# A change to a kernel

A Trainium2 kernel in raw Bass. Each change is traced through the code before it is run; then its result is given, and at the end why.

## The inputs

From the reference program:

~~~python
D_MODEL = 1024
BATCH = 1
SEQ = 512
DEPTH = 2
DEC_BATCH = 8
DEC_SEQ = 1
PAST_LEN = 4096
PAGE_SIZE = 128
N_MIXERS = 2
N_A_LAYERS = (DEPTH + 1) // 2
N_B_LAYERS = DEPTH // 2
D_CONV = D_MODEL
CONV_A_W = 3
D_RNN = D_MODEL
N_RG_BLOCKS = 8
RG_BLOCK = D_RNN // N_RG_BLOCKS
CONV_B_W = 4
RG_C = 8.0
N_GROUPS = 4
EXP_PER_GROUP = 8
N_EXPERTS = N_GROUPS * EXP_PER_GROUP
TOP_K = 2
D_EXPERT = 512
MOE_BLOCK = 128
ALPHA = (2.0 * DEPTH) ** 0.25
BETA = (8.0 * DEPTH) ** -0.25
LN_EPS = 1e-5
kernel_name = "hybrid_shortconv_rglru_hmoe_step"
~~~

The reference program's inputs, by name, type and shape:

~~~text
x_prompt: float32 [1, 512, 1024]
x_sample: float32 [8, 1, 1024]
state_conv_a: float32 [1, 8, 2, 1024]
state_conv_b: float32 [1, 8, 3, 1024]
state_h: float32 [1, 8, 1024]
a_w_in: float32 [1, 1024, 3072]
a_conv_w: float32 [1, 3, 1024]
a_w_out: float32 [1, 1024, 1024]
b_w_in: float32 [1, 1024, 2048]
b_conv_w: float32 [1, 4, 1024]
b_conv_b: float32 [1, 1024]
b_gate_a_w: float32 [1, 8, 128, 128]
b_gate_a_b: float32 [1, 1024]
b_gate_x_w: float32 [1, 8, 128, 128]
b_gate_x_b: float32 [1, 1024]
b_lambda: float32 [1, 1024]
b_w_out: float32 [1, 1024, 1024]
ln1_g: float32 [2, 1024]
ln1_b: float32 [2, 1024]
ln2_g: float32 [2, 1024]
ln2_b: float32 [2, 1024]
moe_w_group: float32 [2, 1024, 4]
moe_w_expert: float32 [2, 1024, 32]
moe_w_gate: float32 [2, 32, 1024, 512]
moe_w_up: float32 [2, 32, 1024, 512]
moe_w_down: float32 [2, 32, 512, 1024]
~~~

## The kernel

This version passes the check below. Parts that the changes do not touch are left out, as marked.

~~~python
from contextlib import ExitStack
import concourse.bass as bass
from concourse import mybir
F32 = mybir.dt.float32
BF16 = mybir.dt.bfloat16
I32 = mybir.dt.int32
ALU = mybir.AluOpType
ACT = mybir.ActivationFunctionType
AX = mybir.AxisListType.X
P = 128
D = 1024
KT = D // P
# ... lines 13 to 15 left out
TT = 104
NT = T // TT
LAST = SEQ - (NT - 1) * TT
HALF = T // 2
DEPTH = 2
# ... lines 21 to 25 left out
GROUPS = 4
EPG = 8
NE = GROUPS * EPG
TOPK = 2
FE = 512
FT = FE // P
FH = FE // 2
ROWS = 64
CAP = ROWS
Q = ROWS // 2
OVER = T * TOPK // CAP
# ... lines 37 to 41 left out
NOROW = 4096
# ... lines 43 to 51 left out
R_GA = R_BB + 1
R_GX = R_GA + 1
# ... lines 54 to 65 left out
IN_BUFS = 2
SUMS, TURN_END, SPREAD = 3, 4, 5
# ... lines 68 to 72 left out
WARM = 12
PAIR = (0, 1, 2, 1, 2, 0, 1, 2)
NC = GROUPS + NE
END = NE - 1
# ... lines 77 to 101 left out
def build(nc, a, outs):
    y_prompt, y_sample, na_p, na_s, nb_p, nb_s, nh_p, nh_s = outs
    with ExitStack() as ctx:
        def sb(name, shape, dt=F32):
            return ctx.enter_context(nc.sbuf_tensor(name, shape, dt))
        def sem(name):
            return ctx.enter_context(nc.semaphore(name))
# ... lines 109 to 116 left out
        C = sb("C", [P, NT * D + TT])
# ... lines 118 to 120 left out
        gb = sb("gb", [P, 2 * DEPTH, KT])
        ident = sb("ident", [P, P])
# ... lines 123 to 125 left out
        before = sb("before", [TT, TT], BF16)
        ones = sb("ones", [TT, TT], BF16)
        iota = sb("iota", [TT, NBLK], BF16)
        slotno = sb("slotno", [TT, ROWS], BF16)
# ... lines 130 to 141 left out
        ps = ctx.enter_context(nc.psum_tensor("ps", [P, 8, 512], F32))
# ... lines 143 to 149 left out
        xk = [C[:TT, i * D:(i + 1) * D] for i in range(NT)]
# ... lines 151 to 173 left out
        gl, el = lg[:, :, :GROUPS], lg[:, :, GROUPS:]
        gsh = route([TT, NT, GROUPS])
        ohg = route([TT, NT, GROUPS])
        elm = route([TT, NT, NE])
        key = route([TT, NT, NE])
        gex = key[:, :, :GROUPS]
        oh = route([TT, TOPK, NT, NE])
        s5 = route([TT, 16, NT])
        ohtok = route([TT, TOPK, NT, NE])
# ... lines 183 to 186 left out
        s10 = route([TT, 12, TOPK * NT])
        rowhot = route([TT, TOPK * NT, CAP])
        rowover = route([TT, TOPK * NT, CAP])
        blkhot = route([TT, TOPK * NT, OVER])
        big8 = route([TT, NE, MAXQ])
        prod = route([TT, TOPK, NT * NE])
        ohdest = ohtok
        cmpq = big8.rearrange("p a b -> p (a b)")[:, :TOPK * NT * MAXQ].rearrange("p (c q) -> p c q", q=MAXQ)
        hotend = prod.rearrange("p k n -> p (k n)").rearrange("p (i s) -> p i s", i=NT)
        endT = Bt[:, 2 * D:2 * D + T]
        blkdest = big8.rearrange("p a b -> p (a b)")[:, :TOPK * NT * OVER].rearrange("p (c o) -> p c o", o=OVER)
# ... lines 198 to 203 stand in the diff
        scaled_ident = Bt[:TT, 2 * D + T:2 * D + T + 9 * TT].rearrange("p (c t) -> p c t", c=9)
        last_ident = C[:TT, NT * D:NT * D + TT]
        def spare(n):
            return ring[:, 2 + n // 2, W3 + (n % 2) * KH * P:W3 + (n % 2 + 1) * KH * P]
        def weight_part(c, j, k):
            w = ring[:, ring_slot(c), :W3].rearrange("p (k j q) -> p k j q", k=KT, j=3)
            return w[:, k * KH:(k + 1) * KH, j, :]
        def sum_part(u, n):
            return spare(3 * (u % 2) + n).rearrange("p (k q) -> p k q", k=KH)
        def token_part(k, hf):
            return xT[:, k * KH:(k + 1) * KH, hf * HALF:(hf + 1) * HALF]
        pieces = ([C[:, 6 * T + n * HALF:6 * T + (n + 1) * HALF] for n in range(6)]
# ... lines 216 to 221 stand in the diff
        yo = [A[:, 3 * D + KT * ROWS:4 * D], Bt[:, 7 * 512:8 * 512], A[:, 2 * D + 512:3 * D]]
        x_in = sems("x_in", NT)
        row_in = sem("row_in")
        wr_in = sem("wr_in")
        pool_c = sem("pool_c")
# ... lines 227 to 235 left out
        L = range(DEPTH)
# ... lines 237 to 264 left out
        xn_done = sem("xn_done")
        x1_out = sem("x1_out")
        mean_ok = sem("mean_ok")
        dev_ok = sem("dev_ok")
        sq2_ok = sem("sq2_ok")
        turned1 = sem("turned1")
        turned2 = sem("turned2")
# ... lines 272 to 278 stand in the diff
        x_done = sem("x_done")
# ... lines 280 to 291 stand in the diff
        over_done = [sem(f"over_done{l}") for l in L]
        gath = [sem(f"gath{l}_{j}") for l in L for j in range(IN_BUFS)]
        t_mm = [sem(f"t_mm{l}") for l in L]
        t_sb = [sem(f"t_sb{l}") for l in L]
        gu_mm = [sem(f"gu_mm{l}") for l in L]
# ... lines 297 to 306 left out
        v_tmm = [sem(f"v_tmm{l}") for l in L]
        v_tsb = [sem(f"v_tsb{l}") for l in L]
# ... lines 309 to 343 left out
        def _(sp):
# ... lines 345 to 347 left out
            def expert(l, pos, e):
                for u, w in enumerate((gates, ups, downs)):
                    s = ring_slot(pos + u)
                    if pos + u - RING == POS_EXP[l]:
                        half = KT * FE // 2
                        sp.wait_ge(freed, freed_after(POS_EXP[l]) - 1)
                        sp.dma_start(ring[:, s, :half], w[l][e][:, :half]).then_inc(loaded[s], 16)
                        room(pos + u)
                        sp.dma_start(ring[:, s, half:], w[l][e][:, half:]).then_inc(loaded[s], 16)
# ... lines 357 to 360 left out
            def input_piece0(c, j, done):
                out = ring[:, ring_slot(c), :W3].rearrange("p (k j q) -> p k j q", k=KT, j=3)
                sp.dma_start(out[:, :, j, :], w_in0[:, :, j, c, :]).then_inc(done, 16)
# ... lines 364 to 384 left out
            for l in L:
# ... lines 386 to 400 left out
                for u in range(U_OUT):
# ... lines 402 to 404 left out
                    if l == 0 and u == 1:
                        sp.wait_ge(zero_ok, 1)
                        for i in range(NT + 1):
                            n_ = TT if i < NT else P - TT
                            sp.dma_start(rows_dram[i * TT:i * TT + n_].rearrange("t k (h n) -> t (k h) n", h=2),
                                         zeros[:n_].unsqueeze(1).broadcast_to([n_, 2 * TOPK, 512])).then_inc(zero_out, 16)
# ... lines 411 to 418 left out
                n_over = sp.value_load(over_i[0:1, OVER:OVER + 1], min_val=0, max_val=OVER)
                with sp.If(n_over > 0):
                    sp.wait_ge(y_mm[l], END)
# ... lines 422 to 432 left out
            sp.dma_start(y_sample[:, 0, :], xk[NT - 1][LAST:]).then_inc(final_out, 16)
        @block.gpsimd
        def _(pool):
            n = [0]
            def step(ins):
                n[0] += 1
                ins.then_inc(pool_c, 1)
                pool.wait_ge(pool_c, n[0])
# ... lines 441 to 447 left out
            pool.memset(ones[:, :], 1.0).then_inc(consts, 1)
# ... lines 449 to 463 left out
            pool.iota(destid[:, :, :], pattern=[[2, TOPK], [4 * TT, NT]], base=-NODEST, channel_multiplier=4,
# ... lines 465 to 468 left out
            for l in L:
                pool.wait_ge(var_ok, l + 1 + l * NT)
                pool.tensor_tensor(stat[:, 3, :], stat[:, 2, :], half_neg[:, :], ALU.pow).then_inc(rstd_ok, 1)
                for i in range(1, NT, 2):
                    pool.wait_ge(xn_done, 2 * NT * l + i + 1)
                    pool.dma_start(x1_dram[l][i * TT:(i + 1) * TT, :], xk[i]).then_inc(x1_out, 16)
# ... lines 475 to 478 left out
                def gather(e):
                    if e >= IN_BUFS:
                        pool.wait_ge(t_mm[l], e - IN_BUFS + 2)
                    pool.indirect_dma_start(
                        out=xg[e % IN_BUFS], out_offset=None, in_=x1_dram[l],
                        in_offset=bass.IndirectOffsetOnAxis(ap=idx[:, e:e + 1], axis=0),
                        bounds_check=T - 1, oob_is_err=False,
                    ).then_inc(gath[IN_BUFS * l + e % IN_BUFS], 16)
                def scatter(rows, where, done):
                    pool.indirect_dma_start(
                        out=half_rows, out_offset=bass.IndirectOffsetOnAxis(ap=where, axis=0),
# ... lines 490 to 496 stand in the diff
                        pool.wait_ge(zero_out, 16 * (NT + 1))
                    if e > OUT_BUFS:
                        d = e - OUT_BUFS - 1
                        pool.wait_ge(y_act[l], d + 1)
                        scatter(yo[d % OUT_BUFS], dest[:, d:d + 1], y_out[d % OUT_BUFS])
                pool.wait_ge(idx_ok[l], 3)
                n_over = pool.value_load(over_i[0:1, OVER:OVER + 1], min_val=0, max_val=OVER)
                with pool.If(n_over > 0):
                    pool.wait_ge(t_mm[l], END + 1)
# ... lines 506 to 508 left out
                    with pool.Fori(0, n_over) as o:
# ... lines 510 to 513 left out
                        pool.indirect_dma_start(
                            out=xg[0], out_offset=None, in_=x1_dram[l],
# ... lines 516 to 529 left out
        def _(pe):
# ... lines 531 to 542 left out
            def turn_tile(x, banks):
                xv = x.rearrange("r (k p) -> r k p", k=KT)
# ... lines 545 to 548 left out
            def warm(n, bank=3):
                for _ in range(n):
                    pe.matmul(ps[:, bank, :P], ident[:, :], ident[:, :], start=True, stop=True)
# ... lines 552 to 609 left out
            EARLY = KT - 2
            def out_part(l, m, lo, hi, free=False):
                for hf in range(2):
                    for k in range(lo, hi):
# ... lines 614 to 617 left out
                        if free and hf == 0 and k == lo:
                            mm.then_inc(freed, free)
                return mm
            for l in L:
# ... lines 622 to 656 left out
                def logits(m, free=0):
# ... lines 658 to 660 left out
                    for hf in range(2):
                        mm = pe.matmul(ps[:NC + 2, 6 + hf, :HALF], wr[:, m, :], xT[:, m, hf * HALF:(hf + 1) * HALF],
                                       start=(m == 0), stop=False)
                        if free and hf == 0:
                            mm.then_inc(freed, free)
                def turn_token(i):
                    if i >= 3:
                        pe.wait_ge(xn_done, 2 * NT * l + i - 2)
                    for m in range(KT):
                        mm = pe.transpose(ps[:TT, 2 * (i % 3) + m // 4, (m % 4) * P:(m % 4 + 1) * P],
                                          xT[:, m, i * TT:(i + 1) * TT], ident[:, :])
                    mm.then_inc(turned1, 1)
# ... lines 673 to 679 left out
                if l == 1:
# ... lines 681 to 684 left out
                    out_part(l, 2, 0, EARLY, free=1)
# ... lines 686 to 689 left out
                for m in range(KT):
# ... lines 691 to 696 left out
                    done = ((EARLY, 0, 0), (KT - 1, KT - 1, KT - 1))[l]
                    if m == FT:
                        pe.wait_ge(loaded[ring_slot(POS_OUT[l] + 1)], load_target(POS_OUT[l] + 1))
                    out_part(l, m, done[m] if m < 3 else 0, KT, free=int(m == FT)).then_inc(out_mm, 1)
                    if m >= 1:
                        logits(m - 1, free=(1 if m == KT - 1 else 0))
# ... lines 703 to 710 left out
                turn_token(0)
                pe.wait_ge(lt_dve, l + 1)
                pe.wait_ge(lt_act, l + 1)
                for i in range(NT):
                    pe.transpose(ps[:TT, 6, i * (NC + 2):(i + 1) * (NC + 2)], lT[:, i * TT:(i + 1) * TT],
# ... lines 716 to 723 stand in the diff
                for j in range(NT):
                    mm = pe.matmul(ps[:TT, 7, (j + 1) * NE:(NT + 1) * NE].rearrange("p (i e) -> p i e", e=NE), ones[:, :],
# ... lines 726 to 739 stand in the diff
                            cols = slice(h * Q, (h + 1) * Q) if width == Q else slice(0, ROWS)
                            mm = pe.matmul(ps[h * ROWS:h * ROWS + width, 5, at:at + n_], hot[:, c, cols], rhs(c),
                                           start=(c == 0), stop=(c == TOPK * NT - 1))
                    return mm
                def destinations():
                    pe.wait_ge(hot_ok, 4 * l + 3)
                    sums(64, NE, rowhot, ROWS, lambda c: ohdest[:, c // NT, c % NT, :]).then_inc(idx_mm, 1)
                def overflow_rows():
# ... lines 748 to 765 stand in the diff
                            mm = pe.matmul(ps[hf * ROWS:(hf + 1) * ROWS, 3, u * FH:(u + 1) * FH],
                                           xgT[:, k, :], ring[:, slot, col:col + FH],
                                           start=(k == 0), stop=(k == KT - 1))
                            if free and (k, hf) in (((KT // 2 - 1, 1) if first else (0, 0)), (KT - 1, 1)):
                                mm.then_inc(freed, 1)
                    return mm
                spare = [ring_slot(POS_EXP[l] + 3 * (END - 1) + u) for u in range(3)]
                def spread_norm(q, g, b):
                    for n_, (r, h, bank) in enumerate(((g, 0, 5), (g, 1, 6), (b, 0, 7), (b, 1, 5))):
                        if n_ == 3:
                            pe.wait_ge(bc_ok, 4 * q + 1)
                        for k in range(4):
                            mm = pe.matmul(ps[:TT, bank, k * P:(k + 1) * P],
                                           feat[:, 4 * h + k, r:r + 1].broadcast_to([P, TT]), ident[:, :],
                                           start=True, stop=True)
                        mm.then_inc(bc_mm, 1)
                def turn_hidden(done, free=False):
                    gv = gated.rearrange("r (p k) -> r k p", k=2)
                    for c in range(2):
                        mm = pe.transpose(ps[:, 4, c * P:(c + 1) * P], gv[:, c, :], ident[:, :])
                        if free and c == 0:
                            mm.then_inc(freed, 1)
                    mm.then_inc(done, 1)
                def down(slot, done):
                    for m in range(FT):
                        at = (m % 2) * P + (m // 2) * ROWS
                        for nh in range(2):
                            mm = pe.matmul(ps[nh * ROWS:(nh + 1) * ROWS, 2, :], hidT[:, at:at + ROWS],
                                           ring[:, slot, m * D + nh * 512:m * D + (nh + 1) * 512],
                                           start=(m == 0), stop=(m == FT - 1))
                    mm.then_inc(done, 1)
                def expert(e, more=True, sums_too=False):
                    pos = POS_EXP[l] + 3 * e
                    slots = [ring_slot(pos + u) for u in range(3)]
                    if e > 0:
                        pe.wait_ge(t_sb[l], e + 2)
                    pe.wait_ge(loaded[slots[0]], load_target(pos))
# ... lines 803 to 811 stand in the diff
                        overflow_rows()
                    pe.wait_ge(hid_ok[l], e + 1)
                    turn_hidden(h_mm[l], not more)
                    pe.wait_ge(loaded[slots[2]], load_target(pos + 2))
                    pe.wait_ge(h_sb[l], e + 1)
                    pe.wait_ge(y_act[l], e)
                    down(slots[2], y_mm[l])
                def turn_end():
                    pe.wait_ge(end_ok, l + 1)
                    for i in range(NT):
                        for h in range(2):
# ... lines 823 to 832 stand in the diff
                        turn_end()
                    if e == SPREAD:
                        pe.wait_ge(endT_ok, l + 1)
                        spread_norm(l, R_G1 + l, R_B1 + l)
                    if l == 1 and e == END - 1:
# ... lines 838 to 840 left out
                n_over = pe.value_load(over_i[0:1, OVER:OVER + 1], min_val=0, max_val=OVER)
                with pe.If(n_over > 0):
                    pe.wait_ge(y_act[l], END)
                    pe.wait_ge(t_sb[l], NE + 1)
                    pe.matmul(ps[:ROWS, 3, :ROWS], ident[:, :ROWS], ident[:, :ROWS], start=True,
                              stop=True).then_inc(v_y[l], 1)
                    with pe.Fori(0, n_over) as o:
                        pe.wait_ge(v_gath[l], o * 16 + 16)
                        pe.matmul(ps[:ROWS, 3, :ROWS], ident[:, :ROWS], ident[:, :ROWS], start=True, stop=True)
                        turn_rows(xg[0], v_tmm[l])
                        pe.wait_ge(v_tsb[l], o + 1)
                        pe.wait_ge(v_load[l], o * 48 + 48)
                        project(0, spare[0], False)
                        project(1, spare[1], False).then_inc(v_gu[l], 1)
# ... lines 855 to 859 left out
                    turn_rows(xg[END % IN_BUFS], v_tmm[l])
                    pe.wait_ge(v_tsb[l], n_over + 1)
                pe.nop()
                expert(END, more=False)
# ... lines 864 to 886 left out
                for i in range(NT):
# ... lines 888 to 891 left out
                    if l == 0:
# ... lines 893 to 895 left out
                        pe.wait_ge(xn_done, NT + i + 1)
# ... lines 897 to 899 left out
                        turn_tile(xk[i], TURN_BANKS[i % 2]).then_inc(turned2, 1)
# ... lines 901 to 906 left out
        def _(act):
            n = [0]
            def step(ins):
                n[0] += 1
                ins.then_inc(act_c, 1)
                act.wait_ge(act_c, n[0])
# ... lines 913 to 928 left out
            for n_, i in enumerate(FIRST_ORDER):
                act.wait_ge(setup_mm, n_ + 1)
                act.activation(xT[:, 4:8, i * TT:(i + 1) * TT],
                               ps[:, FIRST_BANK[i] + 1, :4 * TT].rearrange("p (k t) -> p k t", k=4),
                               ACT.Copy).then_inc(setup_act, 1)
            act.wait_ge(lam_ok, 1)
            act.activation(spx[:, 2, :], spx[:, 1, :], ACT.Exp, scale=-1.0).then_inc(lam_ok, 1)
            def halves(v):
# ... lines 937 to 939 left out
            for c in range(2):
                act.wait_ge(mm_in[0], c + 1)
                act.activation(halves(tmp[c]), banks(c), ACT.Copy).then_inc(ev_a[0], 1)
# ... lines 943 to 954 left out
            for l in L:
                if l == 1:
                    def recurrence_gates(c):
# ... lines 958 to 960 left out
                        act.activation(halves(tmp[2]), banks(2), ACT.Sigmoid,
                                       bias=feat[:, c, R_GA:R_GA + 1]).then_inc(sig_ok, 1)
                        act.wait_ge(mm_gate, 2 * c + 2)
                        act.activation(halves(tmp[3]), banks(3), ACT.Sigmoid,
                                       bias=feat[:, c, R_GX:R_GX + 1]).then_inc(sig_ok, 1)
                        act.wait_ge(sig_ok, 2 * c + 2)
                        act.activation(tmp[4], tmp[2], ACT.Exp, scale=spx[:, 0, c:c + 1]).then_inc(decay_ok, 1)
                        act.activation(tmp[5], tmp[2], ACT.Tanh, scale=spx[:, 0, c:c + 1]).then_inc(decay_ok, 1)
                        act.wait_ge(gelu_in, c + 1)
                        act.activation(tmp[8], tmp[8], ACT.Tanh, scale=GELU_C).then_inc(gelu_ok, 1)
# ... lines 971 to 973 left out
                    for c in range(KT):
                        act.wait_ge(mm_in[1], 2 * c + 1)
                        act.wait_ge(xc_done, c) if c >= 1 else act.wait_ge(pad_ok, 2)
                        act.activation(pad[:, WB - 1:].rearrange("p (a b) -> p a b", a=2), banks(0),
                                       ACT.Copy).then_inc(ev_a[1], 1)
# ... lines 979 to 981 left out
                        act.activation(halves(tmp[c % 2]), banks(1), ACT.Copy).then_inc(ev_b[1], 1)
# ... lines 983 to 985 left out
                def norm_rows(q, scale):
                    for n_, (out, h, bank) in enumerate(((gain, 0, 5), (gain, 1, 6), (shift, 0, 7), (shift, 1, 5))):
                        act.wait_ge(bc_mm, 4 * q + n_ + 1)
                        act.activation(out[:, h * 512:(h + 1) * 512], ps[:TT, bank, :], ACT.Copy,
                                       scale=scale).then_inc(bc_ok, 1)
# ... lines 991 to 1000 left out
                act.activation(new_rows[:n_new].rearrange("r (a b) -> r a b", a=2), ps[:n_new, 0:2, :],
                               ACT.Copy).then_inc(st_sb, 1)
# ... lines 1003 to 1014 left out
                act.activation(lT[:, HALF:], ps[:NC + 2, 7, :HALF], ACT.Copy).then_inc(lt_act, 1)
                def store(i):
                    act.wait_ge(xn_done, 2 * NT * l + i + 1)
                    act.dma_start(x1_dram[l][i * TT:(i + 1) * TT, :], xk[i]).then_inc(row_in, 16)
                act.wait_ge(norm_ok, l + 1 + l * NT)
                for i in range(NT):
                    act.wait_ge(turned1, NT * l + i + 1)
                    if i == NT - 1:
                        act.wait_ge(state_out, 16 * (4, 8)[l])
                    act.activation(xk[i].rearrange("r (a b) -> r a b", a=2), ps[:TT, 2 * (i % 3):2 * (i % 3) + 2, :],
                                   ACT.Identity, bias=stat[:, 4, i:i + 1], scale=stat[:, 3, i:i + 1]).then_inc(xn_done, 1)
# ... lines 1026 to 1035 stand in the diff
                    act.wait_ge(hid_ok[l], e)
                    act.activation(gated, ps[:, 3, :FH], ACT.Silu).then_inc(silu_ok[l], 1)
                    act.wait_ge(y_mm[l], e + 1)
                    j = e % OUT_BUFS
                    if e >= OUT_BUFS:
                        act.wait_ge(y_out[j], rows_target(l, j, e // OUT_BUFS))
                    act.activation(yo[j], ps[:, 2, :], ACT.Copy).then_inc(y_act[l], 1)
                for e in range(END):
# ... lines 1044 to 1047 left out
                    if l == 1 and e == END - 1:
                        norm_rows(DEPTH, 1.0)
                act.wait_ge(idx_ok[l], 3)
                n_over = act.value_load(over_i[0:1, OVER:OVER + 1], min_val=0, max_val=OVER)
                with act.If(n_over > 0):
                    all_rows_out(act, l)
                    with act.Fori(0, n_over) as o:
# ... lines 1055 to 1057 left out
                        act.activation(yo[0], ps[:, 2, :], ACT.Copy).then_inc(v_ya[l], 1)
                        act.wait_ge(v_out[l], o * 16 + 16)
                act.nop()
                expert(END)
                def spread(i):
                    act.wait_ge(mean_ok, NT * l + i + 1)
                    act.activation(picks[l][i][:, 0, :], xk[i], ACT.Square, bias=stat[:, 5, i:i + 1], scale=1.0 / 32,
                                   accum_out=stat[:, 6, i:i + 1]).then_inc(sq2_ok, 1)
                def normal(i):
                    act.wait_ge(norm_ok, l + 1 + l * NT + i + 1)
                    act.activation(xk[i], xk[i], ACT.Identity, bias=stat[:, 4, i:i + 1],
                                   scale=stat[:, 3, i:i + 1]).then_inc(xn_done, 1)
                def into_xT(i):
                    act.wait_ge(turned2, i + 1)
                    for k in range(4, KT):
                        mm = act.activation(xT[:, k, i * TT:(i + 1) * TT],
                                            ps[:, TURN_BANKS[i % 2][1], (k - 4) * TT:(k - 3) * TT], ACT.Identity,
                                            bias=feat[:, k, R_B2:R_B2 + 1], scale=feat[:, k, R_G2:R_G2 + 1])
                    mm.then_inc(xT_act, 1)
                def result(i):
                    rows = prompt_rows(i)
                    act.wait_ge(x_done2, i + 1)
                    act.dma_start(y_prompt[0, i * TT:i * TT + rows, :], xk[i][:rows]).then_inc(final_out, 16)
# ... lines 1081 to 1091 left out
        def _(dve):
            n = [0]
            def step(ins):
                n[0] += 1
                ins.then_inc(dve_c, 1)
                dve.wait_ge(dve_c, n[0])
            def tsc(out, x, s1, op, s2=None, op1=None):
                return dve.tensor_scalar(out, x, s1, s2, op, op1) if op1 else dve.tensor_scalar(out, x, s1, None, op)
            tt, stt = dve.tensor_tensor, dve.scalar_tensor_tensor
            for nh in range(2):
                dve.memset(dest_base[nh * ROWS:(nh + 1) * ROWS, :], float(NODEST + nh)).then_inc(consts, 1)
# ... lines 1103 to 1106 left out
            def token_sums():
                dve.wait_ge(setup_dve, NT)
                dve.wait_ge(setup_act, NT)
                for k in range(KH):
# ... lines 1111 to 1115 left out
                    ins = tt(t4, b[1][0], t2, ALU.subtract)
                ins.then_inc(setup_dve, 1)
            def weight_sums(u):
# ... lines 1119 to 1129 left out
                tt(s4, a12, s2, ALU.subtract).then_inc(setup_dve, 1)
# ... lines 1131 to 1168 left out
            def halves(v):
# ... lines 1170 to 1181 left out
            def add_parts(u):
# ... lines 1183 to 1189 left out
                def added(ready, dst, x, y_):
                    dve.wait_ge(mm_in[0], PLAIN + 7 * u + ready)
# ... lines 1192 to 1213 left out
            for l in L:
                if l == 1:
                    R, I, DEC_A, TH, G1 = tmp[2], tmp[3], tmp[4], tmp[5], tmp[8]
                    dve.wait_ge(xn_done, 2 * NT)
                    dve.wait_ge(turned2, NT)
                    dve.memset(pad[:, :WB - 1], 0.0).then_inc(pad_ok, 1)
                    def conv(c):
# ... lines 1221 to 1229 left out
                        stt(x, pad[:, WB - 1:], tap(R_WB + 3, c), G1, ALU.mult, ALU.add).then_inc(xc_done, 1)
                        dve.wait_ge(xc_done, c + 1)
                    def recurrence(c):
# ... lines 1233 to 1243 left out
                        stt(R, R, -1.0, TH, ALU.add, ALU.mult).then_inc(sq_in, 1)
# ... lines 1245 to 1252 left out
                        stt(hT[:, c, :], G1, 0.5, TH, ALU.mult, ALU.mult).then_inc(h_done[1], 1)
# ... lines 1254 to 1265 left out
                for m in range(KT):
                    dve.wait_ge(out_mm, KT * l + m + 1)
                    stt(halves(xT[:, m, :]), halves(xT[:, m, :]), ALPHA, banks(PAIR[m]), ALU.mult, ALU.add).then_inc(zT_done, 1)
                    if m == 0:
# ... lines 1270 to 1276 left out
                        step(dve.tensor_reduce(csum[:, 1, :], wb.rearrange("p k c -> p c k"), AX, ALU.add))
# ... lines 1278 to 1283 left out
                def by_token(v):
                    return v.unsqueeze(2).broadcast_to([TT, NT, NC])
                def by_logit(c):
                    return ps[:TT, 6, 200 + c * NC:200 + (c + 1) * NC].unsqueeze(1).broadcast_to([TT, NT, NC])
                raw = ps[:TT, 6, :NT * (NC + 2)].rearrange("p (i c) -> p i c", i=NT)
                step(tsc(stat[:, 0, :], raw[:, :, NC], 1.0 / D, ALU.mult))
                step(tt(stat[:, 1, :], stat[:, 0, :], stat[:, 0, :], ALU.mult))
                step(stt(stat[:, 2, :], raw[:, :, NC + 1], 1.0 / D, stat[:, 1, :], ALU.mult, ALU.subtract))
                tsc(stat[:, 2, :], stat[:, 2, :], 0.0, ALU.max, LN_EPS, ALU.add).then_inc(var_ok, 1)
                step(tt(lgm, by_token(stat[:, 0, :]), by_logit(0), ALU.mult))
                step(tt(lg, raw[:, :, :NC], lgm, ALU.subtract))
                dve.wait_ge(rstd_ok, l + 1 + l * NT)
                stt(stat[:, 4, :], stat[:, 0, :], -1.0, stat[:, 3, :], ALU.mult, ALU.mult).then_inc(norm_ok, 1)
                step(tt(lg, lg, by_token(stat[:, 3, :]), ALU.mult))
                step(tt(lg, lg, by_logit(1), ALU.add))
                def v5(k):
                    return s5[:, k, :]
                def v10(k):
                    return s10[:, k, :]
                def over(v, n_):
                    return v.unsqueeze(2).broadcast_to([TT, NT, n_])
                def over10(v, n_):
                    return v.unsqueeze(2).broadcast_to([TT, TOPK * NT, n_])
                def ranks(n_):
                    return rev[:, NE - n_:].unsqueeze(1).broadcast_to([TT, NT, n_])
# ... lines 1309 to 1314 stand in the diff
                step(tt(ohg, over(v5(1), GROUPS), ranks(GROUPS), ALU.not_equal))
# ... lines 1316 to 1321 stand in the diff
                    step(tt(key, key, ranks(NE), ALU.mult))
                    step(dve.tensor_reduce(s10[:, 0, k * NT:(k + 1) * NT], key, AX, ALU.max))
                    step(tt(oh[:, k], over(s10[:, 0, k * NT:(k + 1) * NT], NE), ranks(NE), ALU.is_equal))
                    if k == 0:
                        step(stt(elm, oh[:, k], -2.0 * BIG, elm, ALU.mult, ALU.add))
# ... lines 1327 to 1334 stand in the diff
                pv = prod.rearrange("p k (i e) -> p (k i) e", e=NE)
                step(dve.tensor_reduce(v10(1), pv, AX, ALU.add))
                for k in range(TOPK):
                    b = slice(k * NT, (k + 1) * NT)
                    tt(rowhot[:, b, :], over(s10[:, 1, b], ROWS), slotno[:, :].unsqueeze(1).broadcast_to([TT, NT, ROWS]),
                       ALU.is_equal).then_inc(hot_ok, 1)
                step(dve.tensor_copy(cnt, ps[:TT, 7, NT * NE:(NT + 1) * NE]))
                step(tt(big8, cnt.unsqueeze(2).broadcast_to([TT, NE, MAXQ]),
                        thr[:, :].unsqueeze(1).broadcast_to([TT, NE, MAXQ]), ALU.is_gt))
                step(dve.tensor_reduce(nbl, big8, AX, ALU.add))
                dve.wait_ge(idx_mm, 3 * l + 1)
                for h in range(2):
                    b = slice(h * ROWS, h * ROWS + Q)
                    ins = tsc(idx[b, :NE], ps[b, 5, :NE], float(NOROW), ALU.add)
                ins.then_inc(idx_ok[l], 1)
# ... lines 1350 to 1359 stand in the diff
                step(tt(wts[:, NT:], wts[:, :NT], v5(8), ALU.mult))
                step(tt(v10(11), by_expert(oh)[:, :, END], wts[:, :], ALU.mult))
                step(dve.tensor_tensor_scan(cum, wr[:TT, 0, NC:NC + 1].broadcast_to([TT, NE]), nbl, 0.0, ALU.mult, ALU.add))
                step(tt(start, cum, nbl, ALU.subtract))
                step(tt(pv, by_expert(oh), start.unsqueeze(1).broadcast_to([TT, TOPK * NT, NE]), ALU.mult))
                step(dve.tensor_reduce(v10(2), pv, AX, ALU.add))
                step(tt(cmpq, over10(v10(1), MAXQ), thr[:, :].unsqueeze(1).broadcast_to([TT, TOPK * NT, MAXQ]),
                        ALU.is_ge))
                step(dve.tensor_reduce(v10(3), cmpq, AX, ALU.add))
                def overflow():
                    step(stt(v10(4), v10(3), -float(CAP), v10(1), ALU.mult, ALU.add))
                    step(tsc(v10(5), v10(0), -1.0, ALU.mult, float(NE), ALU.add))
                    step(tsc(v10(6), v10(3), 1.0, ALU.is_ge))
                    step(stt(v10(7), v10(2), float(NE - 1), v10(3), ALU.add, ALU.add))
                    step(tt(v10(7), v10(7), v10(5), ALU.subtract))
                    step(tt(v10(7), v10(7), v10(6), ALU.mult))
                    step(tt(v10(7), v10(7), v10(5), ALU.add))
                    step(tt(rowover, over10(v10(4), ROWS), slotno[:, :].unsqueeze(1).broadcast_to([TT, TOPK * NT, ROWS]),
                            ALU.is_equal))
                    step(tt(blkhot, over10(v10(7), OVER),
                            iota[:, NE:NBLK].unsqueeze(1).broadcast_to([TT, TOPK * NT, OVER]), ALU.is_equal))
                    for k in range(TOPK):
                        b = slice(k * NT, (k + 1) * NT)
                        tt(blkdest[:, b, :], blkhot[:, b, :], over(destid[:, k, :], OVER), ALU.mult)
                        ins = tt(blkhot[:, b, :], blkhot[:, b, :], over(tokid[:, :], OVER), ALU.mult)
                    ins.then_inc(hot_ok, 1)
                    step(tt(ovcmp, cum[0:1, :].unsqueeze(1).broadcast_to([1, OVER, NE]),
                            iota[0:1, :OVER].unsqueeze(2).broadcast_to([1, OVER, NE]), ALU.is_le))
                    step(dve.tensor_reduce(s10[0:1, 8:12, :].rearrange("p a b -> p (a b)")[:, :OVER], ovcmp, AX, ALU.add))
                    dve.wait_ge(idx_mm, 3 * l + 2)
                    tsc(dest[:, :NE], ps[:, 5, 64:64 + NE], dest_base[:, 0:1], ALU.add).then_inc(idx_ok[l], 1)
                def overflow_blocks():
                    dve.wait_ge(idx_mm, 3 * l + 3)
                    for h in range(2):
                        b = slice(h * ROWS, h * ROWS + Q)
                        tsc(idx[b, NE:], ps[b, 5, 128:128 + OVER], float(NOROW), ALU.add)
                    tsc(dest[:, NE:], ps[:, 5, 192:192 + OVER], dest_base[:, 0:1], ALU.add)
# ... lines 1397 to 1420 stand in the diff
                    dve.tensor_copy(hidT, ps[:, 4, :FT * ROWS]).then_inc(ready, 1)
                def expert(e, more=True):
                    dve.wait_ge(silu_ok[l], e + 1)
                    hidden(hid_ok[l])
                    dve.wait_ge(h_mm[l], e + 1)
# ... lines 1426 to 1432 stand in the diff
                def end_rows():
                    step(tt(rowhot, rowhot, over10(v10(11), ROWS), ALU.mult))
                    step(tsc(v10(5), v10(6), -1.0, ALU.mult, 1.0, ALU.add))
                    step(tt(v10(4), v10(11), v10(5), ALU.mult))
                    step(tt(wts[:, :], wts[:, :], v10(4), ALU.subtract))
                    tt(hotend, rowhot[:, :NT, :], rowhot[:, NT:, :], ALU.add).then_inc(end_ok, 1)
                def weight_idents():
                    tt(scaled_ident, ident[:TT, :TT].unsqueeze(1).broadcast_to([TT, 9, TT]),
                       wts[:, :9].unsqueeze(2).broadcast_to([TT, 9, TT]), ALU.mult)
                    tt(last_ident, ident[:TT, :TT], wts[:, 9:10].broadcast_to([TT, TT]), ALU.mult).then_inc(diag_ok, 1)
                def end_turned():
# ... lines 1444 to 1450 stand in the diff
                    if e == 0:
                        end_rows()
                    if e == SUMS:
                        overflow_blocks()
                    if e == TURN_END:
# ... lines 1456 to 1461 left out
                    if SPREAD < e <= SPREAD + NT:
                        ins = residual(e - SPREAD - 1)
                    if e == SPREAD + NT:
                        ins.then_inc(scaled, 1)
                n_over = dve.value_load(over_i[0:1, OVER:OVER + 1], min_val=0, max_val=OVER)
# ... lines 1467 to 1479 stand in the diff
                n2 = l + 1 + l * NT
                def last_expert(i):
                    dve.wait_ge(last_mm, NT * l + i + 1)
                    z = xk[i].rearrange("r (a b) -> r a b", a=2)
                    b0 = SUM_BANK[i % 2]
                    step(stt(z, ps[:TT, b0:b0 + 2, :], 1.0, z, ALU.mult, ALU.add, accum_out=st(0, i)))
                    tsc(st(1, i), st(0, i), -1.0 / D, ALU.mult)
                    tsc(st(5, i), st(0, i), -1.0 / (32 * D), ALU.mult).then_inc(mean_ok, 1)
# ... lines 1488 to 1499 left out
                def deviation(i):
# ... lines 1501 to 1503 left out
                    stt(picks[l][i][:, 1, :], xk[i], st(1, i), gain, ALU.add, ALU.mult).then_inc(dev_ok, 1)
                def affine(i):
                    dve.wait_ge(rstd_ok, n2 + i + 1)
                    dve.wait_ge(dev_ok, i + 1)
                    stt(xk[i], picks[l][i][:, 1, :], st(3, i), shift, ALU.mult, ALU.add).then_inc(x_done2, 1)
                def chosen(i, k):
                    dve.wait_ge(rows_in_sb[i], 16 * (l + 1))
                    step(stt(xk[i], picks[l][i][:, k, :], wts[:, k * NT + i:k * NT + i + 1], xk[i], ALU.mult, ALU.add))
# ... lines 1512 to 1551 left out
~~~

## The check

Each version is built for the chip and then run in the instruction-level simulator with its race detector on. The run must end, and the outputs must be finite and agree with the reference within bounds. A version can fail by a data race, a semaphore race, a deadlock, NaN or inf, wrong values, a read of memory that it has not written, or a refusal by the build. The simulator fills memory that was never written with NaN and refuses most reads of bytes that still belong to an earlier tile.

## Change 1, to the kernel above

~~~diff
--- before.py
+++ after.py
@@ -198,6 +198,9 @@
         lgm = rowover.rearrange("p a b -> p (a b)")[:, :NT * NC].rearrange("p (i c) -> p i c", i=NT)
         ovcmp = Bt[0:1, 0:OVER * NE].rearrange("p (a b) -> p a b", a=OVER)
         picked = sb("picked", [TT, NT + 1, NE], BF16)
+        picked0 = sb("picked0", [TT, NT], BF16)
+        above0 = key[:, :, :EPG - 1]
+        slots0 = rowover[:, :NT, :]
         dest = Bt[:, rt[0]:rt[0] + NBLK].bitcast(I32)
         assert rt[0] + NBLK <= 7 * 512, rt[0]
         assert 2 * D + T + 9 * TT <= rt[0], rt[0]
@@ -216,6 +219,7 @@
                   + [Bt[:, 6 * T + n * HALF:6 * T + (n + 1) * HALF] for n in range(4)]
                   + [ring[:, 6 + n // 3, W3 + (n % 3) * HALF:W3 + (n % 3 + 1) * HALF] for n in range(6)])
         xg = [A[:, i * D:(i + 1) * D] for i in range(IN_BUFS)]
+        rows0 = xg[0][:, :D // 2]
         xgT = A[:, 3 * D:3 * D + KT * ROWS].rearrange("p (k t) -> p k t", k=KT)
         gated = A[:, 2 * D:2 * D + FH]
         hidT = A[:, 2 * D + FH:2 * D + FH + FT * ROWS]
@@ -272,7 +276,7 @@
         xT_dve = sem("xT_dve")
         xT_act = sem("xT_act")
         final_out = sem("final_out")
-        g_mul = [sem(f"g_mul{l}") for l in L]
+        g_mul = sem("g_mul")
         v_mul = [sem(f"v_mul{l}") for l in L]
         var_ok = sem("var_ok")
         rstd_ok = sem("rstd_ok")
@@ -280,12 +284,13 @@
         x_done2 = sem("x_done2")
         scaled = sem("scaled")
         logit_mm = sem("logit_mm")
-        gsh_ok = sem("gsh_ok")
-        gex_ok = sem("gex_ok")
-        d_ok = sem("d_ok")
-        e_ok = sem("e_ok")
+        gaps_ok = sem("gaps_ok")
+        exp_ok = sem("exp_ok")
         pick_ok = sem("pick_ok")
         rank_mm = sem("rank_mm")
+        expert0_dve = sem("expert0_dve")
+        expert0_mm = sem("expert0_mm")
+        rows0_ok = sem("rows0_ok")
         hot_ok = sem("hot_ok")
         idx_mm = sem("idx_mm")
         idx_ok = [sem(f"idx_ok{l}") for l in L]
@@ -490,7 +495,7 @@
                         in_=rows, in_offset=None, bounds_check=2 * TOPK * T - 1, oob_is_err=False,
                     ).then_inc(done, 16)
                 for e in range(END + OUT_BUFS + 1):
-                    if e < NE:
+                    if 0 < e < NE:
                         gather(e)
                     if e == OUT_BUFS + 1:
                         pool.wait_ge(idx_ok[l], 2)
@@ -716,8 +721,23 @@
                                  ident[:NC + 2, :NC + 2])
                 pe.matmul(ps[:TT, 6, 200:200 + 2 * NC], wr[:, 0, NC:NC + 1].broadcast_to([P, TT]),
                           csum[:, :, :].rearrange("p a c -> p (a c)"), start=True, stop=True).then_inc(logit_mm, 1)
-                for i in range(1, NT):
+                for i in range(1, NT - 1):
                     turn_token(i)
+                pe.wait_ge(expert0_dve, 2 * l + 1)
+                pe.matmul(ps[:TT, 7, 256:256 + NT], before[:, :], picked0[:, :], start=True, stop=False)
+                for j in range(NT - 1):
+                    mm = pe.matmul(ps[:TT, 7, 256 + j + 1:256 + NT], ones[:, :],
+                                   picked0[:, j:j + 1].broadcast_to([TT, NT - 1 - j]), start=False, stop=(j == NT - 2))
+                mm.then_inc(expert0_mm, 1)
+                turn_token(NT - 1)
+                pe.wait_ge(expert0_dve, 2 * l + 2)
+                for i in range(NT):
+                    pe.wait_ge(xn_done, 2 * NT * l + i + 1)
+                    xv = xk[i].rearrange("r (p q h b) -> r h q p b", q=2, h=2, b=2)
+                    for h in range(2):
+                        mm = pe.matmul(ps[h * ROWS:(h + 1) * ROWS, 6, :], slots0[:, i, :], xv[:, h],
+                                       start=(i == 0), stop=(i == NT - 1))
+                mm.then_inc(expert0_mm, 1)
                 pe.wait_ge(pick_ok, l + 1)
                 pe.matmul(ps[:TT, 7, :(NT + 1) * NE], before[:, :], picked.rearrange("p i e -> p (i e)"),
                           start=True, stop=False)
@@ -726,14 +746,20 @@
                                    picked[:, j, :].unsqueeze(1).broadcast_to([TT, NT - j, NE]),
                                    start=False, stop=(j == NT - 1))
                 mm.then_inc(rank_mm, 1)
-                pe.wait_ge(xn_done, 2 * NT * l + NT)
-                for c in range(TOPK * NT):
-                    if c % NT == 0:
-                        pe.wait_ge(hot_ok, 4 * l + c // NT + 1)
-                    for h in range(2):
-                        mm = pe.matmul(ps[h * ROWS:h * ROWS + Q, 5, :NE], rowhot[:, c, h * Q:(h + 1) * Q],
-                                       ohtok[:, c // NT, c % NT, :], start=(c == 0), stop=(c == TOPK * NT - 1))
-                mm.then_inc(idx_mm, 1)
+                for q in range(2):
+                    pe.wait_ge(rows0_ok, 2 * l + q + 1)
+                    rv = rows0[:, q * 256:(q + 1) * 256].rearrange("r (p b) -> r b p", b=2)
+                    for b in range(2):
+                        mm = pe.transpose(ps[:, q, b * P:(b + 1) * P], rv[:, b, :], ident[:, :])
+                    mm.then_inc(t_mm[l], 1)
+                def row_numbers():
+                    for c in range(TOPK * NT):
+                        if c % NT == 0:
+                            pe.wait_ge(hot_ok, 4 * l + c // NT + 1)
+                        for h in range(2):
+                            mm = pe.matmul(ps[h * ROWS:h * ROWS + Q, 5, :NE], rowhot[:, c, h * Q:(h + 1) * Q],
+                                           ohtok[:, c // NT, c % NT, :], start=(c == 0), stop=(c == TOPK * NT - 1))
+                    mm.then_inc(idx_mm, 1)
                 def sums(at, n_, hot, width, rhs):
                     for c in range(TOPK * NT):
                         for h in range(2):
@@ -748,18 +774,18 @@
                     pe.wait_ge(hot_ok, 4 * l + 4)
                     sums(128, OVER, rowover, Q, lambda c: blkhot[:, c, :])
                     sums(192, OVER, rowover, ROWS, lambda c: blkdest[:, c, :]).then_inc(idx_mm, 1)
-                def turn_rows(x, done, free=False, halves=False):
+                def turn_rows(x, done, free=False):
                     xv = x.rearrange("r (p k) -> r k p", k=KT)
                     for k in range(KT):
                         mm = pe.transpose(ps[:, k // 4, (k % 4) * P:(k % 4 + 1) * P], xv[:, k, :], ident[:, :])
                         if free and k == 0:
                             mm.then_inc(freed, 1)
-                        if halves and k == KT // 2 - 1:
-                            mm.then_inc(done, 1)
                     mm.then_inc(done, 1)
                 def project(u, slot, free, first=False):
                     for k in range(KT):
                         if first and k % 4 == 0:
+                            if k:
+                                row_numbers()
                             pe.wait_ge(t_sb[l], k // 4 + 1)
                         for hf in range(2):
                             col = k * FE + hf * FH
@@ -803,9 +829,11 @@
                     project(0, slots[0], True, first=(e == 0))
                     pe.wait_ge(loaded[slots[1]], load_target(pos + 1))
                     b = (e + 1) % IN_BUFS
+                    if e == 0:
+                        destinations()
+                    mm = project(1, slots[1], False).then_inc(gu_mm[l], 1)
                     if more:
-                        pe.wait_ge(gath[IN_BUFS * l + b], 16 * ((e + 1) // IN_BUFS + 1))
-                    project(1, slots[1], False).then_inc(gu_mm[l], 1)
+                        pe.wait_ge(gath[IN_BUFS * l + b], 16 * ((e + 1) // IN_BUFS + (b > 0)))
                     if more:
                         turn_rows(xg[b], t_mm[l], True)
                     if sums_too:
@@ -823,10 +851,6 @@
                             mm = pe.matmul(ps[h * ROWS:(h + 1) * ROWS, 6 + i // 4, (i % 4) * TT:(i % 4 + 1) * TT],
                                            hotend[:, i, :], ident[:TT, :TT], start=True, stop=True)
                     mm.then_inc(end_mm, 1)
-                destinations()
-                warm(WARM // 2)
-                pe.wait_ge(gath[IN_BUFS * l], 16)
-                turn_rows(xg[0], t_mm[l], halves=True)
                 for e in range(END):
                     expert(e, sums_too=(e == SUMS))
                     if e == TURN_END:
@@ -1026,10 +1050,21 @@
                     if i % 2 == 1:
                         store(i - 1)
                 store(NT - 1)
-                act.wait_ge(gsh_ok, l + 1)
-                act.activation(gex, gsh, ACT.Exp).then_inc(gex_ok, 1)
-                act.wait_ge(d_ok, l + 1)
-                act.activation(s5[:, 8, :], s5[:, 7, :], ACT.Exp).then_inc(e_ok, 1)
+                act.wait_ge(expert0_mm, 2 * l + 2)
+                for q in range(2):
+                    act.activation(rows0[:, q * 256:(q + 1) * 256], ps[:, 6, q * 256:(q + 1) * 256], ACT.Copy
+                                   ).then_inc(rows0_ok, 1)
+                for q in range(2):
+                    act.wait_ge(t_mm[l], q + 1)
+                    for h in range(2):
+                        for b in range(2):
+                            k, at = 4 * q + 2 * h + b, b * P + h * ROWS
+                            ins = act.activation(xgT[:, k, :], ps[:, q, at:at + ROWS], ACT.Identity,
+                                                 bias=gb[:, 2 * l + 1, k:k + 1], scale=gb[:, 2 * l, k:k + 1])
+                    ins.then_inc(t_sb[l], 1)
+                act.wait_ge(gaps_ok, 2 * l + 2)
+                act.activation(gex, gsh, ACT.Exp).then_inc(exp_ok, 1)
+                act.activation(s5[:, 8, :], s5[:, 7, :], ACT.Exp).then_inc(exp_ok, 1)
                 step(act.activation(gated[:TT, :1], half_neg[:, :1], ACT.Silu))
                 def expert(e):
                     act.wait_ge(gu_mm[l], e + 1)
@@ -1309,6 +1344,10 @@
                 def by_expert(v):
                     return v.rearrange("p k i e -> p (k i) e")
                 step(dve.tensor_reduce(v5(0), gl, AX, ALU.max))
+                step(tt(above0, el[:, :, 1:EPG], over(el[:, :, 0], EPG - 1), ALU.is_gt))
+                tt(v5(12), gl[:, :, 0], v5(0), ALU.is_equal)
+                step(dve.tensor_reduce(v5(11), above0, AX, ALU.add))
+                stt(picked0[:, :], v5(11), float(TOPK), v5(12), ALU.is_lt, ALU.mult).then_inc(expert0_dve, 1)
                 step(tt(ohg, gl, over(v5(0), GROUPS), ALU.is_equal))
                 step(tt(ohg, ohg, ranks(GROUPS), ALU.mult))
                 step(dve.tensor_reduce(v5(1), ohg, AX, ALU.max))
@@ -1316,6 +1355,10 @@
                 step(stt(elm.rearrange("p i (g e) -> p i g e", g=GROUPS),
                          ohg.unsqueeze(3).broadcast_to([TT, NT, GROUPS, EPG]), -BIG,
                          el.rearrange("p i (g e) -> p i g e", g=GROUPS), ALU.mult, ALU.add))
+                dve.wait_ge(expert0_mm, 2 * l + 1)
+                step(stt(v5(13), ps[:TT, 7, 256:256 + NT], 1.0, picked0[:, :], ALU.add, ALU.mult))
+                stt(slots0, slotno[:, :].unsqueeze(1).broadcast_to([TT, NT, ROWS]), 1.0, over(v5(13), ROWS),
+                    ALU.add, ALU.is_equal).then_inc(expert0_dve, 1)
                 for k in range(TOPK):
                     step(dve.tensor_reduce(v5(4 + k), elm, AX, ALU.max))
                     step(tt(key, elm, over(v5(4 + k), NE), ALU.is_equal))
@@ -1327,8 +1370,8 @@
                 tt(picked[:, :NT, :], oh[:, 0], oh[:, 1], ALU.add).then_inc(pick_ok, 1)
                 for k in range(TOPK):
                     step(tt(ohtok[:, k], oh[:, k], over(tokid[:, :], NE), ALU.mult))
-                tt(v5(7), v5(5), v5(4), ALU.subtract).then_inc(d_ok, 1)
-                tt(gsh, gl, over(v5(0), GROUPS), ALU.subtract).then_inc(gsh_ok, 1)
+                tt(v5(7), v5(5), v5(4), ALU.subtract).then_inc(gaps_ok, 1)
+                tt(gsh, gl, over(v5(0), GROUPS), ALU.subtract).then_inc(gaps_ok, 1)
                 dve.wait_ge(rank_mm, l + 1)
                 ranked = ps[:TT, 7, :NT * NE].unsqueeze(1).broadcast_to([TT, TOPK, NT * NE])
                 step(tt(prod, oh.rearrange("p k i e -> p k (i e)"), ranked, ALU.mult))
@@ -1350,10 +1393,10 @@
                 for k in range(TOPK):
                     ins = tt(ohdest[:, k], oh[:, k], over(destid[:, k, :], NE), ALU.mult)
                 ins.then_inc(hot_ok, 1)
-                dve.wait_ge(gex_ok, l + 1)
+                dve.wait_ge(exp_ok, 2 * l + 1)
                 step(dve.tensor_reduce(v5(2), gex, AX, ALU.add))
                 step(dve.reciprocal(v5(3), v5(2)))
-                dve.wait_ge(e_ok, l + 1)
+                dve.wait_ge(exp_ok, 2 * l + 2)
                 step(tsc(v5(9), v5(8), 1.0, ALU.add))
                 step(dve.reciprocal(v5(10), v5(9)))
                 step(tt(wts[:, :NT], v5(3), v5(10), ALU.mult))
@@ -1397,24 +1440,13 @@
                     dve.tensor_copy(over_i[:, OVER:], cum[0:1, NE - 1:])
                     tsc(over_i[:, :OVER], s10[0:1, 8:12, :].rearrange("p a b -> p (a b)")[:, :OVER], float(NE - 1),
                         ALU.min).then_inc(idx_ok[l], 1)
-                def turned_rows(done, half, ready, v):
+                def turned_rows(done, half, ready, v, n_half):
                     dve.wait_ge(done, v)
                     turned = ps[:, 0:2, :].rearrange("p b (k h u q) -> p (b k) h u q", h=2, u=2, q=Q)
                     tt(xgT.rearrange("p k (h q) -> p k h q", h=2), turned[:, :, :, 0, :],
                        gb[:, 2 * l, :].unsqueeze(2).unsqueeze(3).broadcast_to([P, KT, 2, Q]), ALU.mult).then_inc(half, 1)
-                    dve.wait_ge(half, v)
+                    dve.wait_ge(half, n_half)
                     tt(xgT, xgT, gb[:, 2 * l + 1, :].unsqueeze(2).broadcast_to([P, KT, ROWS]), ALU.add).then_inc(ready, 1)
-                def first_rows():
-                    for b in range(2):
-                        dve.wait_ge(t_mm[l], b + 1)
-                        ks = slice(4 * b, 4 * b + 4)
-                        turned = ps[:, b, :].rearrange("p (k h u q) -> p k h u q", h=2, u=2, q=Q)
-                        tt(xgT[:, ks].rearrange("p k (h q) -> p k h q", h=2), turned[:, :, :, 0, :],
-                           gb[:, 2 * l, ks].unsqueeze(2).unsqueeze(3).broadcast_to([P, 4, 2, Q]), ALU.mult
-                           ).then_inc(g_mul[l], 1)
-                        dve.wait_ge(g_mul[l], b + 1)
-                        tt(xgT[:, ks], xgT[:, ks], gb[:, 2 * l + 1, ks].unsqueeze(2).broadcast_to([P, 4, ROWS]),
-                           ALU.add).then_inc(t_sb[l], 1)
                 def hidden(ready):
                     tt(gated, gated, ps[:, 3, FH:2 * FH], ALU.mult).then_inc(ready, 1)
                 def turned_hidden(ready):
@@ -1426,7 +1458,7 @@
                     dve.wait_ge(y_mm[l], e)
                     turned_hidden(h_sb[l])
                     if more:
-                        turned_rows(t_mm[l], g_mul[l], t_sb[l], e + 3)
+                        turned_rows(t_mm[l], g_mul, t_sb[l], e + 3, END * l + e + 1)
                 def residual(i):
                     step(tt(xk[i], xk[i], gain, ALU.mult))
                     return tt(xk[i], xk[i], shift, ALU.add)
@@ -1444,7 +1476,6 @@
                     dve.wait_ge(end_mm, l + 1)
                     dve.tensor_copy(endT[:, :4 * TT], ps[:, 6, :4 * TT])
                     dve.tensor_copy(endT[:, 4 * TT:], ps[:, 7, :TT]).then_inc(endT_ok, 1)
-                first_rows()
                 overflow()
                 for e in range(END):
                     expert(e)
@@ -1467,13 +1498,13 @@
                 with dve.If(n_over > 0):
                     dve.wait_ge(y_mm[l], END)
                     with dve.Fori(0, n_over) as o:
-                        turned_rows(v_tmm[l], v_mul[l], v_tsb[l], o + 1)
+                        turned_rows(v_tmm[l], v_mul[l], v_tsb[l], o + 1, o + 1)
                         dve.wait_ge(v_silu[l], o + 1)
                         hidden(v_hid[l])
                         dve.wait_ge(v_hmm[l], o + 1)
                         turned_hidden(v_hsb[l])
                         dve.wait_ge(v_out[l], o * 16 + 16)
-                    turned_rows(v_tmm[l], v_mul[l], v_tsb[l], n_over + 1)
+                    turned_rows(v_tmm[l], v_mul[l], v_tsb[l], n_over + 1, n_over + 1)
                     dve.memset(stat[:, 7, :], 0.0).then_inc(over_done[l], 1)
                 dve.nop()
                 expert(END, more=False)
~~~

### Trace

**Step 1. The diff in order.**
- Names: `picked0` (bf16 [104, 5]); `above0` over `key[:, :, :7]`; `slots0` over `rowover[:, :5, :]`; `rows0` over `A[:, :512]`, the left half of `xg[0]`.
- Semaphores: two `g_mul` become one; `gsh_ok/gex_ok/d_ok/e_ok` become `gaps_ok/exp_ok`; `expert0_dve`, `expert0_mm`, `rows0_ok` are new. Five go away net of two merges, three come: the count does not grow.
- Pool: `gather(0)` is gone.
- PE: expert-0 ranks in bank 7 columns 256:261, rows by one-hot matmul in bank 6, transposes in banks 0 and 1; `row_numbers` moves into expert 0's first projection, `destinations` between its projections; the `gath` wait and target change; the old start is removed.
- ACT: copies bank 6 to `rows0`, makes `xgT`, then the two Exps.
- DVE: `picked0`, `slots0`; `first_rows` removed; `turned_rows` takes `n_half`.

**Step 2. Is the picked set right?** T = 520, TT = 104, NT = 5. `picked0` is (count above < 2) × (group 0 logit equals the maximum). `above0` compares `el` 1..7 with `el` 0, strictly. The general path breaks ties through `rev`, whose filling is left out; a float tie is remote anyway. `lg` is complete through `step`. `v5(12)` has no `step`, but the reduce after it does, and DVE is a strict FIFO, so the wait on the later reduce's completion also covers it. `s5` has 16 rows, so 11, 12 and 13 fit.

**Step 3. Ranks.** The first matmul covers 256:261 with `start=True`. Then j=0 covers 257:261 (4 columns), j=2 covers 259:261 (2), j=3 covers 260 (1, stop). Each token gets its rank within its tile plus all earlier tiles, as `rank_mm` does. `(rank+1)*picked0` against `slotno+1` gives a one-hot for picked tokens and nothing for value 0. Ranks of 64 and up match no slot, as CAP demands.

**Step 4. Does bank 7 clash?** Its logits were read before `lt_act` and `lt_dve`, which PE waited for. DVE reads 256:261 after `expert0_mm >= 2l+1`; PE meanwhile turns tile 4 into banks 2 and 3. The rank group reopens bank 7 only after `pick_ok`, posted by DVE after that read. Closed, for l=1 as well (3, then 4).

**Step 5. Do the aliases hurt?** `lgm` lies under `slots0`; its last reader is the `step` making `lg`. `rowover` is rewritten in `overflow()`, after DVE's wait on `rank_mm`, and PE issues the rank group after the `slots0` matmuls, with matmuls completing in order. `above0` is consumed before the loop writes `key`; ACT writes `gex` only after `gaps_ok >= 2l+2`, posted after the last `key` read.

**Step 6. Bank 6 matmul.** DVE's raw-logit reads precede `expert0_dve` 2l+2. Each tile waits `xn_done`. Output halves are partitions 0:64 and 64:128, different quadrants, so the two open groups keep separate bits; the Trainium skill's PSUM page puts the zero region at bank × written quadrants. K=104, M=64, N=512 fits one bank. `slots0` shares storage with float `lgm`, so both operands look fp32. The moving operand is [104, 2, 128, 2] while the output is written flat as [64, 512]: equal counts, three free dims. Would the builder want equal shapes? No printed line decides it; it stays a residual risk.

**Step 7. Layout.** Feature is 8p+4q+2h+b. Bank 6 holds it at row 64h+slot, column 256q+2p+b. `rows0` keeps this. The transpose puts it at `ps[p, q, 128b+64h+slot]`. ACT uses k=4q+2h+b and `at=128b+64h`, so `xgT[p,k,slot]` is feature 8p+k. Check k=6: q=1, h=1, b=0, at=64. This equals the old `(p k)` order, and `gb` rows 2l (scale) and 2l+1 (bias) match. Empty slots are zeros, finite.

**Step 8. Is `gb` loaded before ACT reads it?** ACT now reads it. Its wait on `t_mm` follows PE's wait on `expert0_dve`, which follows DVE. The DVE lines from `raw` to the removed `first_rows` are printed and hold no wait for `gb`, so the wait the old reader needed came earlier and carries over.

**Step 9. `A[:, :512]` and `xgT` written earlier than before.** Earlier tenants are partly left out. ACT has passed `state_out` at its target, and PE's matmuls, transposes and DVE's sums precede `expert0_mm`. No printed reader of A runs between the new and old write times.

**Step 10. Banks 0 and 1.** Tile 3 last used them; PE has passed `xn_done` for all five. ACT reads bank q after `t_mm >= q+1`. The next writer is `turn_rows(xg[1])`, after the projection passed `t_sb >= 2`. Different banks while PE fills the second.

**Step 11. Gather counts.** `gather(1)` is first, `gather(2)` waits `t_mm >= 2`, both transposes of `rows0`. PE: e=0, b=1, target 16; e=1, b=0, target 16·1, met by `gather(2)`; e=2, b=1, 32; e=3, b=0, 32; e=30, b=1, 16·16=256, gathers 1,3..31, sixteen. All exact.

**Step 12. `t_sb` and `g_mul`.** ACT gives `t_sb` 1 and 2. DVE's first is 3, behind `t_mm >= 3`, which PE reaches after waiting for 2: ordered writers. `g_mul` gains 31 per layer; targets 1..31, then 32..62, matching `END * l + e + 1`. Overflow passes o+1 and n_over+1, unchanged.

**Step 13. Can the move deadlock?** At k=4 PE runs `row_numbers`, needing `hot_ok` 4l+1 and 4l+2; DVE needs only `rank_mm`, already issued. DVE then waits `idx_mm` 3l+1, posts 4l+3, and waits `exp_ok`, which ACT gives after `gaps_ok`, posted earlier. `destinations` needs 4l+3; `overflow()` waits 3l+2, before expert 0's DVE work. Pool's gather 1 needs `idx_ok` 1, supplied. `t_sb` 1 and 2 from ACT need nothing from DVE later than `pick_ok`. The weight loads hang on SP lines partly left out; those printed wait on `freed`.

**Step 14. Bank 5 and `rowhot`.** Bank 5's tile 2 was read before `xn_done`. `destinations` writes it after `hot_ok` 4l+3, which DVE posts after reading idx. `ohdest` overwrites `ohtok` after `idx_mm` 3l+1. `end_rows` changes `rowhot` after DVE's expert 0, behind `gu_mm`, behind `destinations`. Bank 3's half-open group is untouched by bank 5 work. The removed gath wait's ordering toward xk stores is carried by gather 1.

**Step 15. Weighing.** No fault was found. The riskiest new access is ACT's early write of `rows0` and `xgT`, closed by `act.wait_ge(expert0_mm, 2 * l + 2)` with the `t_mm` waits; the shape of the bank 6 matmul is the main unseen point. The forecast is that the version passes.

Verdict before the run: it passes the check (chance of passing: 82 in 100).

### Result

The version passed the check.

## Why change 1 passed

A near version failed with a data race:

~~~text
PsumBankConflict: PSUM bank conflict (core 0): Activation READ(ps) and the earlier PE WRITE(ps) both use PSUM bank 0, partitions 0-31, and nothing orders them: the earlier instruction is PE instruction #627 and engine Activation is only synchronized with PE instructions through #625.
Prior Instruction I-2080 :  PE Matmult out=[dt.float32@ps_set+384:[[4096, 128], [1, 128]]] in=[dt.float32@ident_set:[[128, 128], [1, 128]], dt.float32@A_set+257:[[4160, 128], [2, 128]]] start_tensor_calc=True stop_tensor_calc=True is_transpose=True tile_size=(128, 128) tile_position=(0, 0)  update:S[t_mm0]++1
[cut]
~~~

From that version to this one:

~~~diff
--- before.py
+++ after.py
@@ -751,5 +751,5 @@
                     rv = rows0[:, q * 256:(q + 1) * 256].rearrange("r (p b) -> r b p", b=2)
                     for b in range(2):
-                        mm = pe.transpose(ps[:, 0, (2 * q + b) * P:(2 * q + b + 1) * P], rv[:, b, :], ident[:, :])
+                        mm = pe.transpose(ps[:, q, b * P:(b + 1) * P], rv[:, b, :], ident[:, :])
                     mm.then_inc(t_mm[l], 1)
                 def row_numbers():
@@ -1059,6 +1059,6 @@
                     for h in range(2):
                         for b in range(2):
-                            k, at = 4 * q + 2 * h + b, (2 * q + b) * P + h * ROWS
-                            ins = act.activation(xgT[:, k, :], ps[:, 0, at:at + ROWS], ACT.Identity,
+                            k, at = 4 * q + 2 * h + b, b * P + h * ROWS
+                            ins = act.activation(xgT[:, k, :], ps[:, q, at:at + ROWS], ACT.Identity,
                                                  bias=gb[:, 2 * l + 1, k:k + 1], scale=gb[:, 2 * l, k:k + 1])
                     ins.then_inc(t_sb[l], 1)
~~~

The riskiest spot is the overlap in expert 0's handoff. ACT posts both `rows0_ok` increments before its first read of the turned rows. PE may therefore write the `q = 1` transposes while ACT, having waited only for `t_mm[l]` ≥ 1, reads the `q = 0` ones. Nothing orders these two. They are safe only because `pe.transpose(ps[:, q, b * P:(b + 1) * P], ...)` and the matching read `ps[:, q, at:at + ROWS]` use bank 0 for q = 0 and bank 1 for q = 1.

The near version put both halves in bank 0, at columns `(2 * q + b) * P`. Its message names that write: `ps_set+384` is q = 1, b = 1, and `A_set+257` is 256 + b of `rows0`. ACT was synchronized with PE only through #625, and the write is #627. The columns were disjoint, but the message counts the bank and partitions. The PSUM page states the same rule: two engines may not use one bank × quadrant at once, whatever the columns.

PE's later writes of banks 0 and 1 follow `pe.wait_ge(t_sb[l], k // 4 + 1)`, which reaches 2 after ACT's last read. `gather(2)` reuses `rows0` only after `t_mm[l]` reaches 2, when the transposes are done. The chip was not run.

The trace in hindsight. The forecast was right. Step 10 decided it: bank q is read after its own count, with "Different banks while PE fills the second." It did not spell out that both `rows0_ok` increments precede ACT's reads, which makes the overlap possible. Step 1 is false at "Five go away net of two merges": six semaphores go and six come, or three net of the merges against three new ones. The conclusion that the count does not grow stands. The pass settles step 6's doubt about the operand shape for this build and simulator. Step 8 infers an earlier wait for `gb`; steps 9, 13 and 14 lean in part on left-out lines, for the tenants of `A`, the weight loads, and the ordering carried by gather 1.

To carry over. When one engine starts reading the first half of a PSUM result while TensorE may still write the second, and no wait separates them, check that the halves lie in different banks or quadrants; disjoint columns of one bank are not enough.
